# A change to a kernel

A Trainium2 kernel in raw Bass. Each change is traced through the code before it is run; then its result is given, and at the end why.

## The inputs

From the reference program:

~~~python
D_MODEL = 1024
BATCH = 1
SEQ = 256
DEPTH = 4
N_MIXERS = 3
RET_HEADS = 4
RET_DK = D_MODEL // RET_HEADS
RET_DV = 2 * RET_DK
RET_CHUNK = 128
GN_EPS = 1e-5
LRU_WIDTH = (5 * D_MODEL) // 4
LRU_BLOCKS = 10
LRU_BLOCK_DIM = LRU_WIDTH // LRU_BLOCKS
CONV_WIDTH = 4
LRU_C = 8.0
MLA_HEADS = 8
MLA_NOPE = 128
MLA_ROPE = 64
MLA_V = 128
MLA_Q_RANK = 384
MLA_KV_RANK = 256
ATTN_BLOCK = 128
D_FF = 4 * D_MODEL
ROPE_BASE = 10000.0
LN_EPS = 1e-5
RMS_EPS = 1e-6
ALPHA = (2.0 * DEPTH) ** 0.25
BETA = (8.0 * DEPTH) ** -0.25
N_RET = (DEPTH + 2) // 3
N_LRU = (DEPTH + 1) // 3
N_MLA = DEPTH // 3
DEPTH_2 = 1
GRID_W = 64
DILATED_GROUPS = ((128, 1), (512, 4), (2048, 16))
N_GROUPS_A = len(DILATED_GROUPS)
HEADS_PER_GROUP_A = 8
HEAD_DIM_A = 64
N_HEADS_A = N_GROUPS_A * HEADS_PER_GROUP_A
GROUP_WIDTH_A = HEADS_PER_GROUP_A * HEAD_DIM_A
A_QKV_WIDTH = 3 * N_HEADS_A * HEAD_DIM_A
BAND_BLK = 64
N_HEADS_B = 8
N_KV_B = 2
GQA_GROUP_B = N_HEADS_B // N_KV_B
HEAD_DIM_B = 128
def setup_inputs(seed=0):
    out = dict(first_inputs(seed))
    for name, value in second_inputs(seed + 1).items():
        if name != "x":
            out[name + "_2"] = value
    return out
def setup_inputs(seed=0):
    import zlib
    import numpy as np
    out = dict(_drawn_inputs(seed))
    spreads = {}
    factors = {'ret_gn_g': 8.0,
     'lru_conv_b': 8.0,
     'lru_b_a': 8.0,
     'lru_b_x': 8.0,
     'mla_q_norm': 8.0,
     'mla_kv_norm': 8.0,
     'mla_w_uq': 3.061,
     'mix_norm_2': 6.994,
     'b_gate_2': 8.0,
     'q_norm_2': 8.0,
     'k_norm_2': 8.0,
     'ffn2_norm_2': 2.87}
    for name, (base, spread) in spreads.items():
        noise = np.random.default_rng([zlib.crc32(name.encode()), seed]).standard_normal(out[name].shape)
        drawn = base * np.exp(spread * noise) if base else spread * noise
        out[name] = __import__('jax').numpy.asarray(drawn.astype(out[name].dtype))
    for name, factor in factors.items():
        out[name] = (out[name] * factor).astype(out[name].dtype)
    return out
~~~

## The kernel

This version passes the check below. Parts that the changes do not touch are left out, as marked.

~~~python
from contextlib import ExitStack
import numpy as np
import concourse.bass as bass
from concourse import mybir
from concourse.alu_op_type import AluOpType as ALU
F32 = mybir.dt.float32
F32R = mybir.dt.float32r
I32 = mybir.dt.int32
ACT = mybir.ActivationFunctionType
AX_X = mybir.AxisListType.X
P = 128
D = 1024
S = 256
TT = S // P
KD = D // P
# ... lines 16 to 30 left out
B_H, B_KV, B_HD = 8, 2, 128
# ... lines 32 to 55 left out
def slab_widths():
    w, first = [], {}
    for layer in range(DEPTH):
# ... lines 59 to 63 left out
        else:
            w += [SLAB, KD * 192, 3 * 768, SLAB, 3 * 768, SLAB, SLAB]
        first["mlp", layer] = len(w)
        w += [SLAB] * (2 * MLP_B)
    for f in range(2):
        first["ffn", f] = len(w)
        w += [SLAB] + [SLAB, 2 * D] * (FFN_B - 1) + [2 * D]
        if f == 0:
            first["hybrid"] = len(w)
            w += [SLAB] * 21
    return w, first
def program(nc, x, positions, slabs, consts, vecs1, vecs2, gains, qk_gain, rel_bias, out):
    WIDTH, FIRST = slab_widths()
# ... lines 77 to 81 left out
    with ctx:
# ... lines 83 to 95 left out
        ht_both = sb("ht_both", [P, KD, 2, S], F32R)
        ht_hi = ht_both[:, :, 0, :]
        ht_lo = ht_both[:, :, 1, :]
# ... lines 99 to 231 left out
        ob_hi = sb("ob_hi", [P, B_H, S], F32R, ar)
        ob_lo = sb("ob_lo", [P, B_H, S], F32R, ar)
# ... lines 234 to 248 left out
        mrg = b_x[:, :, :].rearrange("p t n -> p (t n)")[:, 0:KD * S].rearrange("p (k s) -> p k s", k=KD)
        mrg_t = sb("mrg_t", [P, 2, S], F32, ar)
        off_w(32, ar)
        mrg_hi = sb("mrg_hi", [P, KD, S], F32R, ar)
        mrg_lo = sb("mrg_lo", [P, KD, S], F32R, ar)
# ... lines 254 to 327 left out
        qr_done = sem("qr_done")
        m_max = sem("m_max")
        m_exp = sem("m_exp")
        m_prob = sem("m_prob")
        mo_hi_ready = sem("mo_hi_ready")
        a_max = sem("a_max")
        a_exp = sem("a_exp")
        a_prob = sem("a_prob")
        oa_hi_ready = sem("oa_hi_ready")
        b_squares = sem("b_squares")
        b_ssq = sem("b_ssq")
        b_std = sem("b_std")
        b_roped = sem("b_roped")
        qk_gain_loaded = sem("qk_gain_loaded")
        b_max = sem("b_max")
        b_prob = sem("b_prob")
        ob_hi_ready = sem("ob_hi_ready")
        gate_ready = sem("gate_ready")
        mrg_done = sem("mrg_done")
        mrg_hi_ready = sem("mrg_hi_ready")
        mrg_lo_ready = sem("mrg_lo_ready")
        out_stored = sem("out_stored")
# ... lines 350 to 355 stand in the diff
        turn_of = [0]
        def take(*key, slot=None, times=1):
            if slot is None:
                slot = turn_of[0] % 4
                turn_of[0] += 1
            ticket[key] = (slot, uses[slot])
            uses[slot] += times
        def take_transposes(n, aligned=False, ahead=False):
            if aligned:
                turn_of[0] += -turn_of[0] % 4
            for t in range(TT):
                for half in range(2):
                    take("tr", n, t, half, slot=4 + half if ahead and t == 1 else None)
        take_transposes(0)
        for layer in range(DEPTH):
            if layer % 3 == 0:
                def take_v(hd):
                    for t in range(TT):
                        take("v", layer, hd, t)
                def take_g(hd):
                    for i in range(2):
                        take("g", layer, 2 * hd + i)
# ... lines 378 to 446 left out
                take("mlp", layer, slot, slot=slot, times=MLP_B)
            take_transposes(2 * layer + 2, aligned=layer == DEPTH - 1)
        for slot in range(2):
            take("ffn", 0, slot, slot=slot, times=FFN_B)
        take_transposes(2 * DEPTH + 1)
        for u in range(6):
            take("aq", 0, u)
        for g in range(A_G):
            take("as", 0, g)
        for i in range(2):
            for t in range(TT):
                take("av", i, t)
        for hd in range(A_H):
            if hd + 1 < A_H:
                for g in range(A_G):
                    take("as", hd + 1, g)
            if hd in BESIDE_A:
                take(*BESIDE_A[hd][0])
            for g in range(A_G):
                take("at", hd, g)
            if hd in BESIDE_A:
                take(*BESIDE_A[hd][1])
# ... lines 469 to 489 stand in the diff
        for slot in range(2):
            take("ffn", 1, slot, slot=slot, times=FFN_B)
        def psum(*key):
            return bank[ticket[key][0]]
        def full(*key):
            slot, n = ticket[key]
            return bank_full[slot], n + 1
        def read(*key):
            slot, n = ticket[key]
            return bank_read[slot], n + 1
        def read_sem(*key):
            return bank_read[ticket[key][0]]
        released = {}
        used_count = 0
        def acc_number(n):
            return n if n < 2 * DEPTH else n - 1
        def ret_slab(layer, name):
            return FIRST["mix", layer] + RET_ORDER.index(name)
        def by_down(slab_list, n):
            nonlocal used_count
            for g in slab_list[:-1]:
                used_count += 1
                released[g] = (slab_used, used_count)
            released[slab_list[-1]] = (acc_full, 2 * acc_number(n) + 2)
        for layer in range(DEPTH):
            g0 = FIRST["mix", layer]
# ... lines 516 to 533 left out
            g0 = FIRST["mlp", layer]
# ... lines 535 to 540 left out
        for f in range(2):
            g0 = FIRST["ffn", f]
# ... lines 543 to 548 left out
        g0 = FIRST["hybrid"]
        for half in range(2):
# ... lines 551 to 555 left out
        for i in range(4):
            released[g0 + 12 + i] = full("gt", 2 * i + 1)
        released[g0 + 16] = full("wa", 3)
        for i in range(2):
            released[g0 + 17 + i] = full("wb", 2 * i + 1)
# ... lines 561 to 570 left out
        for layer in range(DEPTH):
            AFTER_NORM[2 * layer] = FIRST["mlp", layer]
            AFTER_NORM[2 * layer + 1] = FIRST["mix", layer + 1] if layer + 1 < DEPTH else FIRST["ffn", 0]
        AFTER_NORM.update({N_LN: None, N_LN + 1: FIRST["hybrid"], N_LN + 2: FIRST["ffn", 1], N_LN + 3: N_SLABS})
        HALVED = {}
        for f in range(2):
            for b in range(FFN_B):
                HALVED[FIRST["ffn", f] + (0 if b == 0 else 2 * b - 1)] = FFN_B * f + b + 1
        AHEAD = {FIRST["mlp", layer]: layer + 1 for layer in range(DEPTH)}
# ... lines 580 to 582 left out
        for g0, g1 in [(FIRST["mix", layer], FIRST["mlp", layer]) for layer in range(DEPTH)] \
                + [(FIRST["hybrid"], FIRST["ffn", 1])]:
# ... lines 585 to 638 left out
        def _(pool):
# ... lines 640 to 646 left out
            for n in range(N_NORMS):
# ... lines 648 to 687 left out
                ins = nc.gpsimd.tensor_tensor(w_lo[slot][:, 0:half], raw[slot][:, 0:half],
                                              w_hi[slot][:, 0:half].bitcast(F32), ALU.subtract)
# ... lines 690 to 692 left out
                nc.gpsimd.tensor_tensor(w_lo[slot][:, half:], raw[slot][:, half:],
                                        w_hi[slot][:, half:].bitcast(F32), ALU.subtract).then_inc(lo_ready, 1)
        @block.tensor
        def _(pe):
# ... lines 697 to 701 left out
            def pair(ap):
                return ap[:, :].rearrange("p (a s) -> p a s", a=2)
# ... lines 704 to 707 left out
            def need(g):
                pe.wait_ge(lo_ready, g + 1)
# ... lines 710 to 713 left out
            def up_pair(key, g, offsets, kn, kstep, xhi, xlo, i0=0):
                s = g % 2
                wait_free(*key)
                for j, off in enumerate(offsets):
                    for k in range(kn):
                        if xhi is ht_hi:
# ... lines 720 to 724 left out
            def up_one(key, g, j, off, kn, kstep, xhi, xlo):
                s = g % 2
                if j == 0:
                    wait_free(*key)
                for k in range(kn):
                    a = k * kstep + off
                    m = up(psum(*key)[:, j * S:(j + 1) * S], w_hi[s][:, a:a + P], w_lo[s][:, a:a + P],
                           xhi[:, k, :], xlo[:, k, :], k == 0, k == kn - 1)
                if j == 1:
                    m.then_inc(bank_full[ticket[key][0]], 1)
            def tokens(key, g, t, width, kn, kstep, off, xhi, xlo, i0=0):
# ... lines 736 to 739 left out
                for k in range(kn):
                    if xhi is ht_hi:
# ... lines 742 to 822 left out
            def first_hidden_tile(layer, t):
                g = FIRST["mlp", layer]
# ... lines 825 to 827 left out
                for q in range(4):
                    if t == 0:
                        pe.wait_ge(bank_read[q], ticket["mlp", layer, q][1])
                    for k in range(KD):
                        need_ht(k, [t])
                        a = k * 512 + q * P
                        nc.tensor.matmul(pair(bank[q])[:, :, c], w_hi[g % 2][:, a:a + P], ht_both[:, k, :, c],
                                         start=t == 0 and k == 0, stop=False)
            def first_hidden_low(layer):
                g = FIRST["mlp", layer]
                for half in range(2):
                    pe.wait_ge(*((ahead_lo, layer + 1) if half == 0 else (lo_ready, g + 1)))
                    for q in range(4):
                        for k in range(4 * half, 4 * half + 4):
                            a = k * 512 + q * P
                            m = nc.tensor.matmul(bank[q][:, 0:S], w_lo[g % 2][:, a:a + P], ht_hi[:, k, :],
                                                 start=False, stop=k == KD - 1)
# ... lines 845 to 852 left out
            def first_values():
                for q in range(4):
                    if q < 3:
                        pe.wait_ge(quarter_lo, q + 1)
                    else:
                        need(0)
                    for t in range(TT):
# ... lines 860 to 863 left out
                        for k in range(2 * q, 2 * q + 2):
                            need_ht(k, [t])
                            w = slice(k * 512, k * 512 + 512)
                            nc.tensor.matmul(psum(*key)[:, :], ht_hi[:, k, c], w_hi[0][:, w], start=k == 0, stop=False)
                            nc.tensor.matmul(psum(*key)[:, :], ht_hi[:, k, c], w_lo[0][:, w], start=False, stop=False)
                            m = nc.tensor.matmul(psum(*key)[:, :], ht_lo[:, k, c], w_hi[0][:, w], start=False,
                                                 stop=k == KD - 1)
# ... lines 871 to 885 left out
            def retention(layer):
                j = layer // 3
                def slab(name):
                    g = ret_slab(layer, name)
                    need(g)
                    return g
                def gate(hd):
                    g = slab(f"g{hd}")
                    for i in range(2):
                        up_pair(("g", layer, 2 * hd + i), g, (i * 256, i * 256 + P), KD, 512, ht_hi, ht_lo)
                def values(hd):
                    g = slab(f"v{hd}")
                    for t in range(TT):
                        tokens(("v", layer, hd, t), g, t, 512, KD, 512, 0, ht_hi, ht_lo)
# ... lines 900 to 937 left out
                for s in range(4):
                    g = slab("qk"[s // 2] + str(s % 2))
                    for i in range(2):
                        up_pair(("qk", layer, 2 * s + i), g, (i * 256, i * 256 + P), KD, 512, ht_hi, ht_lo)
# ... lines 942 to 967 left out
            def lru(layer):
                g0 = FIRST["mix", layer]
                def branch(s):
                    g = g0 + s + (s > 2)
                    need(g)
                    for i in range(2):
                        up_pair(("lin", 2 * s + i), g, (i * 256, i * 256 + P), KD, 512, ht_hi, ht_lo)
                for s in range(3):
                    branch(s)
                need(g0 + 3)
# ... lines 978 to 989 left out
                def blocks_ready(i):
                    need(g0 + 6 + i)
# ... lines 992 to 1007 left out
            def mla(layer):
                g0 = FIRST["mix", layer]
                def latents(s, t):
                    need(g0 + s)
                    w = 512 if s == 0 else 192
                    tokens(("c", s, t), g0 + s, t, w, KD, w, 0, ht_hi, ht_lo)
# ... lines 1014 to 1028 left out
                def beside(kind, *which):
                    if kind == "qn":
                        i, = which
                        g = g0 + 2 + 2 * (i // 2)
                        need(g)
                        c = i % 2 * 256
                        up_pair(("qn", i), g, (c, c + P), 3, 768, m_chi, m_clo)
                    elif kind == "qr":
                        s, = which
                        need(g0 + 2 + 2 * s)
# ... lines 1039 to 1064 left out
                need(g0 + 3)
# ... lines 1066 to 1118 left out
                def heads_ready(i):
                    need(g0 + 5 + i)
# ... lines 1121 to 1125 left out
            def mlp(layer):
                g0 = FIRST["mlp", layer]
                before = [ticket["mlp", layer, q][1] for q in range(4)]
                par = g0 % 2
                def hidden(b, count, slot):
                    pe.wait_ge(lo_ready, count)
                    for q in range(4):
                        pe.wait_ge(bank_read[q], before[q] + b)
                        for k in range(KD):
# ... lines 1135 to 1138 left out
                            m = nc.tensor.matmul(bank[q][:, 0:S], w_lo[slot][:, a:a + P], ht_hi[:, k, :],
                                                 start=False, stop=k == KD - 1)
                        m.then_inc(bank_full[q], 1)
                def second_hidden():
                    pe.wait_ge(hi_ready, g0 + 2)
                    for q in range(4):
                        pe.wait_ge(bank_read[q], before[q] + 1)
                        for k in range(KD):
# ... lines 1147 to 1150 left out
                    for q in range(4):
                        for k in range(KD):
                            a = k * 512 + q * P
                            m = nc.tensor.matmul(bank[q][:, 0:S], w_lo[1 - par][:, a:a + P], ht_hi[:, k, :],
                                                 start=False, stop=k == KD - 1)
# ... lines 1156 to 1174 left out
            def ffn(f):
                g0 = FIRST["ffn", f]
# ... lines 1177 to 1179 left out
                def hidden(b, count, slot):
                    pe.wait_ge(lo_half, b + (FFN_B * f + 1))
                    for i, n in ((0, n0), (1, n1)):
# ... lines 1183 to 1185 left out
                        for j in range(2):
                            for k in range(KD):
                                need_ht(k)
                                a = i * (SLAB // 2) + k * 256 + j * P
                                m = up(bank[i][:, j * S:(j + 1) * S], w_hi[slot][:, a:a + P],
                                       w_lo[slot][:, a:a + P], ht_hi[:, k, :], ht_lo[:, k, :],
                                       k == 0, k == KD - 1)
# ... lines 1193 to 1211 left out
            def hybrid():
                g0 = FIRST["hybrid"]
                def rows_a(half, u):
                    g = g0 + 5 * half + u // 2
                    need(g)
                    c = u % 2 * 256
                    up_pair(("aq", half, u), g, (c, c + P), KD, 512, ht_hi, ht_lo)
                def values_a(i, t):
                    need(g0 + AV_SLAB[i])
                    tokens(("av", i, t), g0 + AV_SLAB[i], t, 512, KD, 512, 0, ht_hi, ht_lo)
                def rows_b(s, t):
                    need(g0 + 9 + s)
                    tokens(("b", s, t), g0 + 9 + s, t, 512, KD, 512, 0, ht_hi, ht_lo)
                def gates(i):
                    need(g0 + 12 + i // 2)
                    c = i % 2 * 256
                    up_pair(("gt", i), g0 + 12 + i // 2, (c, c + P), KD, 512, ht_hi, ht_lo)
# ... lines 1229 to 1257 left out
                for hd in range(A_H):
# ... lines 1259 to 1262 left out
                    for g in range(A_G):
                        key = ("at", hd, g)
                        wait_free(*key)
                        for kb in range(2):
                            for t in range(TT):
                                o = kb * S + t * P
                                m = nc.tensor.transpose(psum(*key)[:, o:o + P],
                                                        a_p[hd % 2][:, t, g, kb * P:(kb + 1) * P], ident)
                        m.then_inc(bank_full[ticket[key][0]], 1)
                    beside(hd, 1)
                    key = ("ao", hd)
                    wait_free(*key)
                    r = 64 * (hd % 2)
                    if hd == 4:
                        for t in range(TT):
                            pe.wait_ge(*read("av", 2, t))
                    for g in range(A_G):
                        pe.wait_ge(*read("at", hd, g))
                        for kb in range(2):
                            m = nc.tensor.matmul(psum(*key)[r:r + 64, 0:S], a_v[:, kb, g, hd * 64:(hd + 1) * 64],
                                                 a_pt[:, g, kb * S:(kb + 1) * S],
                                                 start=g == 0 and kb == 0, stop=g == A_G - 1 and kb == 1)
# ... lines 1285 to 1291 stand in the diff
                        pe.wait_ge(b_roped, t + 1)
                        for j in range(2):
                            o = j * S + t * P
# ... lines 1295 to 1304 stand in the diff
                                             b_qk[:, B_H + hd // 4, :], start=True, stop=True)
                    m.then_inc(bank_full[ticket[key][0]], 1)
                def branch_a(i):
                    need(g0 + 16)
                    if i == 0:
# ... lines 1310 to 1316 stand in the diff
                    key = ("bp", hd)
                    wait_free(*key)
                    pe.wait_ge(b_prob, hd + 1)
                    for kb in range(2):
                        for t in range(TT):
                            o = kb * S + t * P
# ... lines 1323 to 1335 stand in the diff
                    o = (hd % 2) * S
                    v0 = (B_H + B_KV + hd // 4) * P
                    for kb in range(2):
                        m = nc.tensor.matmul(psum("bo", hd // 2)[:, o:o + S], b_x[:, kb, v0:v0 + P],
# ... lines 1340 to 1347 stand in the diff
                    need(g0 + 17 + s)
                    for i in range(2):
                        up_pair(("wb", 2 * s + i), g0 + 17 + s, (i * 256, i * 256 + P), KD, 512, ob_hi, ob_lo)
                def merged(s):
                    need(g0 + 19 + s)
                    pe.wait_ge(mrg_lo_ready, 2 * s + 2)
                down_end(N_LN + 2, True, slab_used, *((g0 + 19 + s, 4, mrg_hi, mrg_lo, 4 * s, lambda s=s: merged(s))
                                                      for s in range(2)), a_ahead=3, b_ahead=3)
            pe.wait_ge(ident_loaded, 16)
            for t in range(TT):
                pe.wait_ge(x_loaded[t], 16)
                transposes(None, t)
            for layer in range(DEPTH):
                (retention, lru, mla)[layer % 3](layer)
                mlp(layer)
            ffn(0)
            hybrid()
            ffn(1)
        @block.scalar
        def _(act):
            steps = [0]
            split_next = [QUARTERED]
# ... lines 1370 to 1396 left out
            def split_half(half):
                g = split_next[0]
                if half == 0:
                    split_free(g)
                hi_of_half(g, half)
                split_next[0] += half
            def copy_bank(key, dst, width=512):
                act.wait_ge(*full(*key))
                nc.scalar.activation(dst, psum(*key)[:, 0:width], ACT.Copy).then_inc(read_sem(*key), 1)
            def pair(ap):
                return ap[:, :].rearrange("p (a s) -> p a s", a=2)
            def ht_parts(n, tiles=range(TT)):
                for t in tiles:
                    for half in range(2):
                        key = ("tr", n, t, half)
                        act.wait_ge(*full(*key))
                        nc.scalar.activation(ht_hi[:, 4 * half:4 * half + 4, t * P:(t + 1) * P],
# ... lines 1414 to 1448 left out
            def parameters():
                act.wait_ge(set_up, 3)
                act.wait_ge(*full("vec", 0))
                nc.scalar.activation(vec[:, 0:V_ONE], psum("vec", 0)[:, 0:V_ONE], ACT.Copy)\
                    .then_inc(read_sem("vec", 0), 1)
                act.wait_ge(*full("vec", 1))
                nc.scalar.activation(vec[:, V_ONE:V_ONE + V_TWO], psum("vec", 1)[:, 0:V_TWO], ACT.Copy)\
                    .then_inc(read_sem("vec", 1), 1)
                for g in range(A_G):
                    act.wait_ge(*full("bias", g))
                    nc.scalar.activation(brow[:, g, :], psum("bias", g)[0:A_H, :], ACT.Copy)\
                        .then_inc(read_sem("bias", g), 1)
# ... lines 1461 to 1463 left out
            def retention(layer):
                j = layer // 3
                def gate(hd):
                    for i in range(2 * hd, 2 * hd + 2):
                        key = ("g", layer, i)
                        act.wait_ge(*full(*key))
                        nc.scalar.activation(ret_g[:, 2 * i:2 * i + 2, :], pair(psum(*key)), ACT.Silu)\
                            .then_inc(read_sem(*key), 1)
# ... lines 1472 to 1516 left out
            def lru(layer):
                g0 = FIRST["mix", layer]
# ... lines 1519 to 1523 left out
                def gelu(i):
# ... lines 1525 to 1527 left out
                    nc.scalar.activation(lru_gate[:, c:c + 2, :], pair(psum(*key)), ACT.Gelu_apprx_tanh)\
                        .then_inc(read_sem(*key), 1)
                for i in range(5):
                    key = ("lin", i)
                    act.wait_ge(*full(*key))
                    nc.scalar.activation(lru_rec[:, 2 * i:2 * i + 2, 3:S + 3], pair(psum(*key)), ACT.Copy)\
                        .then_inc(read_sem(*key), 1)
# ... lines 1535 to 1539 left out
                split_half(0)
                conv_hi(6)
                conv_hi(7)
                split_half(1)
                conv_hi(8)
                conv_hi(9)
                for n in range(LRU_N):
# ... lines 1547 to 1551 left out
                    ins.then_inc(read_sem(*key), 1)
                    if n in (3, 6):
                        split_half(n // 6)
# ... lines 1555 to 1590 left out
            def mla(layer):
                g0 = FIRST["mix", layer]
# ... lines 1593 to 1643 left out
                for hd in range(MLA_H):
# ... lines 1645 to 1649 left out
                    if hd >= 4:
                        split_half(hd % 2)
                    if hd % 2 == 1:
                        key = ("mo", hd // 2)
                        act.wait_ge(*full(*key))
                        nc.scalar.activation(mo_hi[hd // 4][:, hd % 4 - 1:hd % 4 + 1, :], pair(psum(*key)), ACT.Copy)\
                            .then_inc(mo_hi_ready, 1)
            def mlp(layer):
                g0 = FIRST["mlp", layer]
# ... lines 1659 to 1671 left out
            def ffn(f):
                g0 = FIRST["ffn", f]
                n0 = ticket["ffn", f, 0][1]
                n1 = ticket["ffn", f, 1][1]
                def silu(b):
                    act.wait_ge(bank_full[0], b + (n0 + 1))
                    nc.scalar.activation(ffn_s[:, :, :], pair(bank[0]), ACT.Silu).then_inc(bank_read[0], 1)
# ... lines 1679 to 1694 left out
            def hybrid():
                def rows_a(half, u):
                    key = ("aq", half, u)
                    act.wait_ge(*full(*key))
                    if u < A_G:
                        nc.scalar.activation(a_qk[half][:, 2 * u:2 * u + 2, ::-1], pair(psum(*key)), ACT.Copy,
                                             scale=A_HD ** -0.5).then_inc(read_sem(*key), 1)
                    else:
                        nc.scalar.activation(a_qk[half][:, 2 * u:2 * u + 2, :], pair(psum(*key)), ACT.Copy)\
                            .then_inc(read_sem(*key), 1)
                def values_a(i, t):
# ... lines 1706 to 1708 left out
                    else:
                        act.wait_ge(*full(*key))
                        c = 256 * (i // 2)
                        nc.scalar.activation(a_v[:, t, 0:2, c:c + 256], pair(psum(*key)), ACT.Copy)\
                            .then_inc(read_sem(*key), 1)
                def rows_b(s, t):
                    copy_bank(("b", s, t), b_x[:, t, 512 * s:512 * s + 512])
                def gates(i):
                    key = ("gt", i)
# ... lines 1718 to 1722 left out
                    ins.then_inc(read_sem(*key), 1)
# ... lines 1724 to 1747 left out
                    beside(hd, 0)
                    for g in range(A_G):
                        copy_bank(("at", hd, g), a_pt[:, g, :])
                    if hd > 0:
                        split_one()
                    beside(hd, 1)
                    key = ("ao", hd)
                    r = 64 * (hd % 2)
                    act.wait_ge(*full(*key))
                    nc.scalar.activation(oa_hi[r:r + 64, hd // 2, ::-1], psum(*key)[r:r + 64, 0:S], ACT.Copy)\
                        .then_inc(oa_hi_ready, 1)
                for t in range(TT):
                    for s in range(3):
                        act.wait_ge(*read("b", s, t))
                    nc.scalar.activation((b_t, b_o)[t][:, :, :], b_x[:, t, 0:1280].rearrange("p (h d) -> p h d", h=10),
                                         ACT.Square).then_inc(b_squares, 1)
                for t in range(TT):
                    act.wait_ge(b_ssq, t + 1)
                    nc.scalar.activation(b_ss[:, t, :], b_ss[:, t, :], ACT.Sqrt, bias=eps[:, 1:2], scale=1.0 / B_HD)\
                        .then_inc(b_std, 1)
                for i in range(5):
# ... lines 1769 to 1775 stand in the diff
                    act.wait_ge(b_max, hd + 1)
                    if hd >= 2:
                        act.wait_ge(*full("bp", hd - 2))
                    for t in range(TT):
                        ins = nc.scalar.activation(b_p[hd % 2][:, t, :], psum(*key)[:, t * S:(t + 1) * S], ACT.Exp,
                                                   bias=b_nm[:, hd % 2, t:t + 1], scale=B_SCALE,
                                                   accum_out=b_sum[:, hd % 2, t:t + 1])
                    ins.then_inc(read_sem(*key), 1)
                exps_b(0)
                for hd in range(B_H):
# ... lines 1786 to 1795 stand in the diff
                        nc.scalar.activation(ob_hi[:, hd - 1:hd + 1, :], pair(psum(*key)), ACT.Copy)\
                            .then_inc(ob_hi_ready, 1)
                for branch in range(2):
                    c = slice(KD * branch, KD * branch + KD)
                    for i in range(4 * branch, 4 * branch + 4):
                        act.wait_ge(*read("gt", i))
                    nc.scalar.activation(gate[:, c, :], gate[:, c, :], ACT.Sigmoid).then_inc(gate_ready, 1)
                split_one()
                for s in range(2):
                    for i in range(2):
                        q = 2 * s + i
                        if q == 3:
                            split_one()
                        act.wait_ge(mrg_done, q + 1)
                        nc.scalar.activation(mrg_hi[:, 2 * q:2 * q + 2, :], mrg[:, 2 * q:2 * q + 2, :], ACT.Copy)\
                            .then_inc(mrg_hi_ready, 1)
                    if s == 0:
                        split_one()
            ht_parts(0, [0])
            quarter(0, 0)
            ht_parts(0, [1])
            for q in range(1, 4):
# ... lines 1818 to 1840 left out
            hybrid()
# ... lines 1842 to 1847 left out
        def _(dve):
# ... lines 1849 to 1854 left out
            def split(g, i=0):
# ... lines 1856 to 1858 left out
                if g in AHEAD:
                    dve.wait_ge(hi_ready, g + 1)
                    for half, done in enumerate((ahead_lo, lo_ready)):
                        c = slice(half * SLAB // 2, (half + 1) * SLAB // 2)
                        nc.vector.tensor_tensor(w_lo[slot][:, c], raw[slot][:, c], w_hi[slot][:, c].bitcast(F32),
                                                ALU.subtract).then_inc(done, 1)
                elif g in HALVED:
                    half = SLAB // 2
                    dve.wait_ge(hi_half, i + HALVED[g])
                    nc.vector.tensor_tensor(w_lo[slot][:, 0:half], raw[slot][:, 0:half],
                                            w_hi[slot][:, 0:half].bitcast(F32), ALU.subtract).then_inc(lo_half, 1)
                    dve.wait_ge(hi_ready, i * 2 + (g + 1))
                    nc.vector.tensor_tensor(w_lo[slot][:, half:], raw[slot][:, half:],
                                            w_hi[slot][:, half:].bitcast(F32), ALU.subtract).then_inc(lo_ready, 1)
                elif g in PIPED:
                    for half, (done, n) in enumerate(((piped_half, PIPED[g]), (hi_ready, g + 1))):
                        c = slice(half * SLAB // 2, (half + 1) * SLAB // 2)
                        dve.wait_ge(done, n)
                        ins = nc.vector.tensor_tensor(w_lo[slot][:, c], raw[slot][:, c], w_hi[slot][:, c].bitcast(F32),
                                                      ALU.subtract)
                    ins.then_inc(lo_ready, 1)
                else:
                    dve.wait_ge(hi_ready, i * 2 + (g + 1))
                    nc.vector.tensor_tensor(w_lo[slot][:, 0:w], raw[slot][:, 0:w], w_hi[slot][:, 0:w].bitcast(F32),
                                            ALU.subtract).then_inc(lo_ready, 1)
            def low_half(g, half):
                slot, c = g % 2, slice(half * SLAB // 2, (half + 1) * SLAB // 2)
                ins = nc.vector.tensor_tensor(w_lo[slot][:, c], raw[slot][:, c], w_hi[slot][:, c].bitcast(F32),
                                              ALU.subtract)
# ... lines 1888 to 1894 left out
            def pair(ap):
                return ap[:, :].rearrange("p (a s) -> p a s", a=2)
            def twice(table):
                return table[:, :].unsqueeze(1).to_broadcast([P, 2, S])
            def ht_part(n, t, half):
# ... lines 1900 to 1903 left out
                nc.vector.tensor_tensor(ht_lo[:, c, q], psum(*key)[:, :].rearrange("p (c q) -> p c q", c=4),
                                        ht_hi[:, c, q].bitcast(F32), ALU.subtract).then_inc(read_sem(*key), 1)
# ... lines 1906 to 1909 left out
            def norm_tile(n, t, before=None, early=None):
# ... lines 1911 to 1938 left out
                def centred(c):
                    return nc.vector.scalar_tensor_tensor(h[:, t, c], h[:, t, c], mv[:, t, 0:1], g_tab[:, c],
                                                          ALU.subtract, ALU.mult)
# ... lines 1942 to 1972 left out
            def quarter(g, q):
                slot, c = g % 2, slice(q * QUARTER, (q + 1) * QUARTER)
                dve.wait_ge(*((quarter_hi, 3 * g + q + 1) if q < 3 else (hi_ready, g + 1)))
                nc.vector.tensor_tensor(w_lo[slot][:, c], raw[slot][:, c], w_hi[slot][:, c].bitcast(F32), ALU.subtract)\
# ... lines 1977 to 1992 left out
            def retention(layer):
                j = layer // 3
                g0 = FIRST["mix", layer]
# ... lines 1996 to 1999 left out
                for s in range(4):
                    for i in range(2):
# ... lines 2002 to 2007 left out
                        nc.vector.tensor_tensor(rope_c, pair(psum(*key)), twice(ret_cos), ALU.mult)
                        nc.vector.tensor_tensor(rope_s, pair(psum(*key)), twice(ret_sin), ALU.mult)\
                            .then_inc(read_sem(*key), 1)
                        dve.wait_ge(*read(*key))
                        nc.vector.tensor_tensor(dst[:, hd, 0, :], rope_c[:, 0, :], rope_s[:, 1, :], ALU.subtract)
# ... lines 2013 to 2027 left out
                for hd in range(RET_H):
                    key = ("sc", layer, hd)
                    dve.wait_ge(*full(*key))
                    nc.vector.tensor_tensor(ret_s[:, hd, :], psum(*key)[:, 0:384], decay[:, hd, :], ALU.mult)\
                        .then_inc(read_sem(*key), 1)
                scaled_gate(0)
                def group_norm(hd):
                    for t in range(TT):
# ... lines 2036 to 2043 left out
                        nc.vector.tensor_scalar(ret_y[:, t, :], psum(*key)[:, :], gmv[:, 0:1], grs[:, 0:1],
                                                ALU.subtract, ALU.mult).then_inc(read_sem(*key), 1)
                        dve.wait_ge(*read(*key))
                def gated(hd):
                    for t in range(TT):
# ... lines 2049 to 2052 left out
                        nc.vector.tensor_tensor(ret_t[:, :, :], psum(*key)[:, :].rearrange("p (c q) -> p c q", c=4),
                                                ret_g[:, 4 * hd:4 * hd + 4, q], ALU.mult).then_inc(read_sem(*key), 1)
                        dve.wait_ge(ry_hi_ready, 8 * j + 2 * hd + t + 1)
                        nc.vector.tensor_tensor(ry_lo[hd % 2][:, :, q], ret_t[:, :, :],
                                                ry_hi[hd % 2][:, :, q].bitcast(F32), ALU.subtract)\
# ... lines 2058 to 2075 left out
            def lru(layer):
                g0 = FIRST["mix", layer]
# ... lines 2078 to 2091 left out
                def conv_lo(n):
                    dve.wait_ge(u_hi, n + 1)
                    nc.vector.tensor_tensor(lu_lo[:, n % 6, :], lru_u[:, n, :], lu_hi[:, n % 6, :].bitcast(F32),
                                            ALU.subtract).then_inc(u_lo, 1)
# ... lines 2096 to 2144 left out
                def gated_lo(i):
# ... lines 2146 to 2149 left out
                    nc.vector.tensor_tensor(lu_lo[:, c, :], lru_u[:, a:b, :], lu_hi[:, c, :].bitcast(F32),
                                            ALU.subtract).then_inc(y_lo, 1)
# ... lines 2152 to 2163 left out
            def mla(layer):
                g0 = FIRST["mix", layer]
# ... lines 2166 to 2171 left out
                def latent_chunks(i):
# ... lines 2173 to 2177 left out
                    ins.then_inc(read_sem(*key), 1)
                    dve.wait_ge(*read(*key))
                def latents_lo(i):
                    c = (slice(0, 3), slice(3, 5))[i]
                    dve.wait_ge(c_hi, i + 1)
                    nc.vector.tensor_tensor(m_clo[:, c, :], m_cv[:, c, :], m_chi[:, c, :].bitcast(F32), ALU.subtract)\
# ... lines 2184 to 2197 left out
                nc.vector.tensor_copy(m_x[:, 0, :], psum(*key)[:, 0:S]).then_inc(read_sem(*key), 1)
# ... lines 2199 to 2207 left out
                nc.vector.tensor_tensor(m_xs[:, 0, :], psum(*key)[:, 0:S], mla_sin[:, :], ALU.mult)\
                    .then_inc(read_sem(*key), 1)
# ... lines 2210 to 2216 left out
                def rotated(s):
# ... lines 2218 to 2221 left out
                    nc.vector.tensor_tensor(m_xs[:, :, :], pair(psum(*key)), twice(mla_sin), ALU.mult)\
                        .then_inc(read_sem(*key), 1)
# ... lines 2224 to 2226 left out
                def masked(hd):
# ... lines 2228 to 2232 left out
                    nc.vector.scalar_tensor_tensor(p[:, :], psum(*key)[:, 0:384], MLA_SCALE, causal, ALU.mult, ALU.add)\
                        .then_inc(read_sem(*key), 1)
# ... lines 2235 to 2246 left out
                for hd in range(MLA_H):
# ... lines 2248 to 2254 left out
                    if hd % 2 == 1:
                        key = ("mo", hd // 2)
                        dve.wait_ge(mo_hi_ready, hd // 2 + 1)
                        nc.vector.tensor_tensor(mo_lo[hd // 4][:, hd % 4 - 1:hd % 4 + 1, :], pair(psum(*key)),
                                                mo_hi[hd // 4][:, hd % 4 - 1:hd % 4 + 1, :].bitcast(F32),
                                                ALU.subtract)\
                            .then_inc(read_sem(*key), 1)
            def mlp(layer):
                g0 = FIRST["mlp", layer]
# ... lines 2264 to 2275 left out
                def low(b, slot=0):
                    dve.wait_ge(mid_hi, b + (base + 1))
                    dve.wait_ge(relu_done, b + (base + 1))
                    nc.vector.tensor_tensor(mlp_lo[slot][:, :, :], mlp_sq[:, :, :], mlp_hi[slot][:, :, :].bitcast(F32),
                                            ALU.subtract).then_inc(mid_lo, 1)
# ... lines 2281 to 2298 left out
            def ffn(f):
                g0 = FIRST["ffn", f]
# ... lines 2301 to 2303 left out
                def value(b):
                    dve.wait_ge(bank_full[1], b + (n1 + 1))
                    dve.wait_ge(bank_read[0], b + (n0 + 1))
                    nc.vector.tensor_tensor(ffn_v[:, :, :], pair(bank[1]), ffn_s[:, :, :], ALU.mult)\
                        .then_inc(bank_read[1], 1)
                def low(b, slot=0):
                    dve.wait_ge(ffn_hi_done, b + (base + 1))
                    nc.vector.tensor_tensor(ffn_lo[slot][:, :, :], ffn_v[:, :, :], ffn_hi[slot][:, :, :].bitcast(F32),
                                            ALU.subtract).then_inc(ffn_lo_done, 1)
# ... lines 2313 to 2326 left out
            def hybrid():
                split_one()
                split_one()
                def biased(hd):
# ... lines 2331 to 2334 left out
                    for g in range(A_G):
# ... lines 2336 to 2339 left out
                        nc.vector.tensor_tensor(p[:, :, g, :], pair(psum(*key)), window, ALU.add)\
                            .then_inc(read_sem(*key), 1)
# ... lines 2342 to 2358 left out
                for hd in range(A_H):
# ... lines 2360 to 2368 left out
                    nc.vector.tensor_tensor(oa_lo[r, hd // 2, ::-1], psum(*key)[r, 0:S],
                                            oa_hi[r, hd // 2, ::-1].bitcast(F32), ALU.subtract)\
                        .then_inc(read_sem(*key), 1)
# ... lines 2372 to 2376 left out
                for t in range(TT):
# ... lines 2378 to 2380 left out
                    for hd in range(10):
                        ins = nc.vector.scalar_tensor_tensor(xs[:, hd, :], xs[:, hd, :], b_rs[:, t, hd:hd + 1],
                                                             b_gain[:, hd // B_H, :], ALU.mult, ALU.mult)
# ... lines 2384 to 2387 left out
                    tt = b_t[:, :, :].rearrange("p h (two f) -> p h two f", two=2)
                    oo = b_o[:, :, :].rearrange("p h (two f) -> p h two f", two=2)
                    nc.vector.tensor_tensor(tt[:, :, 0, :], ev[:, :, 0, :], cos, ALU.mult)
                    nc.vector.tensor_tensor(tt[:, :, 1, :], ev[:, :, 1, :], sin, ALU.mult)
                    nc.vector.tensor_tensor(oo[:, :, 0, :], ev[:, :, 0, :], sin, ALU.mult)
                    link(nc.vector.tensor_tensor(oo[:, :, 1, :], ev[:, :, 1, :], cos, ALU.mult))
                    nc.vector.tensor_tensor(ev[:, :, 0, :], tt[:, :, 0, :], tt[:, :, 1, :], ALU.subtract)
                    nc.vector.tensor_tensor(ev[:, :, 1, :], oo[:, :, 0, :], oo[:, :, 1, :], ALU.add)\
                        .then_inc(b_roped, 1)
                    dve.wait_ge(b_roped, t + 1)
                    if t == 0:
                        split_one()
                def maxima(hd):
                    key = ("bs", hd)
                    dve.wait_ge(*full(*key))
                    link(nc.vector.tensor_reduce(b_nm[:, hd % 2, :], pair(psum(*key)), AX_X, ALU.max, negate=True))
                    nc.vector.tensor_scalar(b_nm[:, hd % 2, :], b_nm[:, hd % 2, :], B_SCALE, None, ALU.mult)\
                        .then_inc(b_max, 1)
                def normed_b(hd):
                    p = b_p[hd % 2]
                    dve.wait_ge(*read("bs", hd))
                    link(nc.vector.reciprocal(b_rec[:, hd % 2, :], b_sum[:, hd % 2, :]))
# ... lines 2410 to 2432 stand in the diff
                    dve.wait_ge(gate_ready, 1)
                    dve.wait_ge(*full(*key))
                    nc.vector.tensor_tensor(mrg[:, 2 * i:2 * i + 2, :], pair(psum(*key)), gate[:, 2 * i:2 * i + 2, :],
                                            ALU.mult).then_inc(read_sem(*key), 1)
                split_one()
                for s in range(2):
                    for i in range(2 * s, 2 * s + 2):
                        key = ("wb", i)
                        c = slice(2 * i, 2 * i + 2)
                        dve.wait_ge(gate_ready, 2)
                        dve.wait_ge(*full(*key))
                        if i > 0:
                            dve.wait_ge(mrg_done, i)
                        nc.vector.tensor_tensor(mrg_t[:, :, :], pair(psum(*key)), gate[:, 8 + 2 * i:8 + 2 * i + 2, :],
                                                ALU.mult).then_inc(read_sem(*key), 1)
                        dve.wait_ge(*read(*key))
                        nc.vector.tensor_tensor(mrg[:, c, :], mrg[:, c, :], mrg_t[:, :, :], ALU.add).then_inc(mrg_done, 1)
                        dve.wait_ge(mrg_hi_ready, i + 1)
                        nc.vector.tensor_tensor(mrg_lo[:, c, :], mrg[:, c, :], mrg_hi[:, c, :].bitcast(F32), ALU.subtract)\
                            .then_inc(mrg_lo_ready, 1)
                    split_one()
            ht_parts(0, [0])
# ... lines 2455 to 2467 left out
            link(nc.vector.tensor_scalar(turn[:, :, :], turn[:, :, :], 12582912.0, 12582912.0, ALU.add, ALU.subtract))
# ... lines 2469 to 2492 left out
            hybrid()
# ... lines 2494 to 2524 left out
    for hd in range(RET_H):
# ... lines 2526 to 2612 left out
~~~

## The check

Each version is built for the chip and then run in the instruction-level simulator with its race detector on. The run must end, and the outputs must be finite and agree with the reference within bounds. A version can fail by a data race, a semaphore race, a deadlock, NaN or inf, wrong values, a read of memory that it has not written, or a refusal by the build. The simulator fills memory that was never written with NaN and refuses most reads of bytes that still belong to an earlier tile.

## Change 1, to the kernel above

~~~diff
--- before.py
+++ after.py
@@ -350,6 +350,7 @@
         BESIDE_A = {hd: [("aq", 1, 2 * hd), ("aq", 1, 2 * hd + 1)] for hd in range(3)}
         BESIDE_A[3] = [("av", 2, t) for t in range(TT)]
         BESIDE_A.update({4 + s: [("b", s, t) for t in range(TT)] for s in range(3)})
+        B_FIRST = (4, 0, 1, 2, 3)
         BESIDE_M = {0: [("qn", 2), ("qr", 1)], 1: [("rot", 2)], 2: [("qn", 3), ("mv", 0, 1)], 3: [("mv", 1, 1)]}
         uses = [0] * 8
         ticket = {}
@@ -469,21 +470,21 @@
             take("ao", hd)
         for i in range(5):
             take("gt", i)
-        for i in range(5):
+        for i in B_FIRST:
             take("bt", i)
         take("bs", 0, slot=0)
+        take("gt", 5, slot=4)
         for hd in range(B_H):
             if hd + 1 < B_H:
                 take("bs", hd + 1, slot=(hd + 1) % 2)
             take("bp", hd, slot=2 + hd % 2)
-            if hd < 6 and hd % 2 == 0:
-                take("gt", 5 + hd // 2, slot=(4, 5, 4)[hd // 2])
-            if hd >= 6:
-                take("wa", hd - 6, slot=(5, 4)[hd - 6])
+            if hd in (1, 3):
+                take("gt", 6 + hd // 2, slot=(5, 4)[hd // 2])
+            if hd >= 5:
+                take("wa", hd - 5, slot=(5, 4, 0)[hd - 5])
             if hd % 2 == 0:
                 take("bo", hd // 2, slot=6 + hd // 2 % 2)
-        for i in range(2, 4):
-            take("wa", i, slot=i - 2)
+        take("wa", 3, slot=1)
         for i in range(4):
             take("wb", i, slot=(2, 3, 0, 1)[i])
         take_transposes(2 * DEPTH + 2, aligned=True)
@@ -1285,7 +1286,7 @@
                     m.then_inc(bank_full[ticket[key][0]], 1)
                 for i in range(5):
                     gates(i)
-                for i in range(5):
+                for i in B_FIRST:
                     key = ("bt", i)
                     wait_free(*key)
                     for t in range(TT):
@@ -1295,10 +1296,10 @@
                             hd = 2 * i + j
                             m = nc.tensor.transpose(psum(*key)[:, o:o + P], b_x[:, t, hd * P:(hd + 1) * P], ident)
                     m.then_inc(bank_full[ticket[key][0]], 1)
-                for i in range(5):
-                    pe.wait_ge(*read("bt", i))
                 def score_b(hd):
                     key = ("bs", hd)
+                    pe.wait_ge(*read("bt", B_H // 2))
+                    pe.wait_ge(*read("bt", hd // 2))
                     wait_free(*key)
                     for t in range(TT):
                         m = nc.tensor.matmul(psum(*key)[:, t * S:(t + 1) * S], b_qk[:, hd, t * P:(t + 1) * P],
@@ -1310,7 +1311,12 @@
                         for hd in range(A_H):
                             pe.wait_ge(*read("ao", hd))
                     up_pair(("wa", i), g0 + 16, (i * 256, i * 256 + P), 4, D, oa_hi, oa_lo)
+                def gate_column(c):
+                    i, j = 5 + c // 2, c % 2
+                    need(g0 + 12 + i // 2)
+                    up_one(("gt", i), g0 + 12 + i // 2, j, i % 2 * 256 + j * P, KD, 512, ht_hi, ht_lo)
                 score_b(0)
+                gate_column(0)
                 for hd in range(B_H):
                     if hd + 1 < B_H:
                         score_b(hd + 1)
@@ -1323,13 +1329,10 @@
                             m = nc.tensor.transpose(psum(*key)[:, o:o + P],
                                                     b_p[hd % 2][:, t, kb * P:(kb + 1) * P], ident)
                     m.then_inc(bank_full[ticket[key][0]], 1)
-                    if hd < 6:
-                        g = g0 + 12 + (5 + hd // 2) // 2
-                        need(g)
-                        up_one(("gt", 5 + hd // 2), g, hd % 2, (5 + hd // 2) % 2 * 256 + hd % 2 * P, KD, 512,
-                               ht_hi, ht_lo)
+                    if hd < 5:
+                        gate_column(hd + 1)
                     else:
-                        branch_a(hd - 6)
+                        branch_a(hd - 5)
                     if hd % 2 == 0:
                         wait_free("bo", hd // 2)
                     pe.wait_ge(*read("bp", hd))
@@ -1340,8 +1343,7 @@
                                              b_pt[hd % 2][:, kb * S:(kb + 1) * S], start=kb == 0, stop=kb == 1)
                     if hd % 2 == 1:
                         m.then_inc(bank_full[ticket["bo", hd // 2][0]], 1)
-                for i in range(2, 4):
-                    branch_a(i)
+                branch_a(3)
                 for i in range(4):
                     pe.wait_ge(*read("bo", i))
                 for s in range(2):
@@ -1769,7 +1771,7 @@
                     gates(i)
                     if i % 2 == 1:
                         split_one()
-                for i in range(5):
+                for i in B_FIRST:
                     copy_bank(("bt", i), b_qk[:, 2 * i:2 * i + 2, :].rearrange("p a s -> p (a s)"))
                 def exps_b(hd):
                     key = ("bs", hd)
@@ -1786,10 +1788,10 @@
                     if hd + 1 < B_H:
                         exps_b(hd + 1)
                     copy_bank(("bp", hd), b_pt[hd % 2][:, :])
-                    if hd % 4 >= 2:
-                        split_half(hd % 2)
-                    if hd in (1, 3, 5):
+                    if hd in (0, 2, 4):
                         gates(5 + hd // 2)
+                    if hd in (1, 2, 5, 6):
+                        split_half((hd + 1) % 2 if hd < 3 else hd - 5)
                     if hd % 2 == 1:
                         key = ("bo", hd // 2)
                         act.wait_ge(*full(*key))
@@ -2410,23 +2412,25 @@
                     for t in range(TT):
                         ins = nc.vector.tensor_scalar(p[:, t, :], p[:, t, :], b_rec[:, hd % 2, t:t + 1], None, ALU.mult)
                     ins.then_inc(b_prob, 1)
+                def low_b(i):
+                    key = ("bo", i)
+                    dve.wait_ge(ob_hi_ready, i + 1)
+                    nc.vector.tensor_tensor(ob_lo[:, 2 * i:2 * i + 2, :], pair(psum(*key)),
+                                            ob_hi[:, 2 * i:2 * i + 2, :].bitcast(F32), ALU.subtract)\
+                        .then_inc(read_sem(*key), 1)
                 maxima(0)
                 for hd in range(B_H):
                     normed_b(hd)
                     if hd + 1 < B_H:
                         maxima(hd + 1)
-                    if hd in (0, 1, 3, 4):
-                        g = FIRST["hybrid"] + 15 + hd // 3
-                        half = hd - 3 * (hd // 3)
+                    if hd in (2, 4, 6):
+                        low_b(hd // 2 - 1)
+                    if hd in (0, 1, 2, 3):
+                        g, half = FIRST["hybrid"] + 15 + hd // 2, hd % 2
                         dve.wait_ge(*((piped_half, PIPED[g]) if half == 0 else (hi_ready, g + 1)))
                         low_half(g, half)
                         split_next[0] += half
-                    if hd % 2 == 1:
-                        key = ("bo", hd // 2)
-                        dve.wait_ge(ob_hi_ready, hd // 2 + 1)
-                        nc.vector.tensor_tensor(ob_lo[:, hd - 1:hd + 1, :], pair(psum(*key)),
-                                                ob_hi[:, hd - 1:hd + 1, :].bitcast(F32), ALU.subtract)\
-                            .then_inc(read_sem(*key), 1)
+                low_b(B_H // 2 - 1)
                 split_one()
                 for i in range(4):
                     key = ("wa", i)
~~~

### Trace

1. The hunks in order.
 - Setup: `B_FIRST = (4, 0, 1, 2, 3)`.
 - Tickets: `bt` is taken in that order. `gt` 5 is taken before the head loop in slot 4, `gt` 6 and 7 at hd 1 and 3 in slots 5 and 4. `wa` 0 to 2 go at hd 5, 6, 7 in slots 5, 4, 0, and `wa` 3 in slot 1.
 - PE: `bt` transposes follow `B_FIRST`. The five waits on `read("bt", i)` are replaced by two inside `score_b`.
 - PE: `gate_column(c)` writes half a `gt` bank. Column 0 follows `score_b(0)` and column hd+1 comes in hd 0 to 4.
 - PE: `branch_a(hd - 5)` for hd 5 to 7, then `branch_a(3)`.
 - ACT: `bt` copies follow `B_FIRST`. `gates` runs at hd 0, 2, 4 and `split_half` at hd 1, 2, 5, 6.
 - DVE: `low_b` handles `ob_lo` at hd 2, 4, 6 and after the loop. `low_half` runs at hd 0 to 3.

2. Do tickets and issue order agree in each bank?
 - Slot 0: bs0, bs2, bs4, bs6, wa2, wb2. PE issues bs6 in hd 5 and wa2 in hd 7.
 - Slot 1: bs1, bs3, bs5, bs7, wa3, wb3. Slot 2: bp0, 2, 4, 6, wb0. Slot 3: bp1, 3, 5, 7, wb1.
 - Slot 4: gt5 (columns 0, 1), gt7 (columns 4, 5 in hd 3, 4), wa1 (hd 6).
 - Slot 5: gt6 (columns 2, 3 in hd 1, 2), wa0 (hd 5).
 - Slots 6 and 7: bo0, bo2 and bo1, bo3.
 Every list matches the PE program. The five `bt` keys rotate through slots 0 to 3 in the same `B_FIRST` order on tickets, PE and ACT, so their counts match too.

3. Gate column arithmetic. c=0 gives i=5, j=0, slab g0+14, offset 256. c=1 gives j=1, offset 384. c=2 gives gt6, slab g0+15, offset 0. c=5 gives gt7, j=1, offset 384. `up_one` calls `wait_free` at j=0 and increments at j=1, one increment per ticket. The j=1 `start` clears bits over the whole 2 KiB bank (the Trainium skill, PSUM). Column j=0 has already finished its sum, its data stays, and nothing accumulates on it again. Fine.

4. Does `score_b` read `b_qk` rows not yet copied? It reads row `hd` and row `B_H + hd // 4`, that is 8 or 9. ACT writes rows 2i and 2i+1 for `bt` i. Rows 8, 9 come from `bt` 4, awaited by `read("bt", B_H // 2)`, and row hd by `read("bt", hd // 2)`. For hd=0 these are 4 and 0, for hd=3 they are 4 and 1, for hd=7 they are 4 and 3. Each wait precedes the matmul.

5. What else did the removed five waits protect? Bank reuse: bs0 in slot 0 and bs1 in slot 1 may follow a `bt` still being copied. `score_b` and the `bp` block each call `wait_free(*key)` on their own ticket, which counts that `bt`. ACT issues all five `bt` copies before `exps_b(0)`, so these waits need nothing from later work. Can another increment meet a `read("bt", ..)` wait early? The next use of that bank starts only after `wait_free` on the `bt` read, so count n+1 can only be the `bt` copy. Closed.

6. Slab 15 for gt6. PE hd 1 needs `lo_ready` for g0+15. DVE does half 0 at hd 0 and half 1 at hd 1, after `maxima(2)`, which needs bs2. PE issues `score_b(2)` at the start of hd 1, before the gate column. ACT's `split_one` at gates i=3 is the hi part that counts for this slab, before the exponentials. No cycle.

7. Slab 16 is split one head earlier. ACT hd 1 calls `split_half((1 + 1) % 2)`, half 0, and hd 2 calls half 1. Are slab 14's weights still being read? `released[g0 + 12 + i] = full("gt", 2 * i + 1)` makes slab 14 free at gt5 full, now PE hd 0. `split_half` runs `split_free(g)` at half 0, whose body is left out. `released` holds the new ticket. DVE hd 2 waits `piped_half` before writing `w_lo` half 0 and hd 3 waits `hi_ready` before half 1, so both follow that release. PE needs slab 16 in hd 5. Closed.

8. Slab 17: ACT hd 5 and 6 give halves hd-5 = 0 and 1. Slab 15 is released by gt7 full, issued by PE in hd 4. DVE's `split_next` passes 15 and 16 inside the loop and reaches 17 for the following `split_one`; ACT then reaches 18. The counters end where they ended before.

9. Can the three queues lock?
 - ACT hd 0: `exps_b(1)`, copy bp0, then `gates(5)` waits gt5. PE issues column 1 right after bp0 and before it waits on `read("bp", 0)`. Runs.
 - ACT hd 2 waits gt6, issued in PE hd 2 after bp2. bp2 needs `b_prob` 3 from `normed_b(2)`, which precedes the new `low_b(0)`.
 - DVE hd 2: `low_b(0)` waits `ob_hi_ready` 1, from ACT hd 1 after bo0. PE finishes bo0 in hd 1, needing slab 15 from DVE hd 1. `low_half(16, 0)` waits ACT hd 1. Runs.
 - DVE hd 3: `hi_ready` for 16 comes from ACT hd 2, which needs PE hd 2 and `maxima(3)` in DVE hd 2.
 - DVE hd 6: `low_b(2)` waits bo2, PE hd 5, behind `branch_a(0)`, which needs slab 16 from DVE hd 3. ACT hd 5 first does slab 17 half 0, released in PE hd 4.
 - The last `low_b(3)` waits ACT hd 7, PE hd 7. `branch_a(2)` there needs bs6 read, done in ACT hd 5. Runs.

10. Banks 6 and 7 are read later by DVE. bo2 calls `wait_free` at PE hd 4; bo0's read comes from `low_b(0)` in DVE hd 2. bo3 at PE hd 6 waits on `low_b(1)` in DVE hd 4. Neither DVE point waits on those PE points. ACT's read of the same bank comes first, through `ob_hi_ready`, so no bank conflict.

11. `low_b` indices: i=0..3 at hd 2, 4, 6 and the end, slices 0:2 to 6:8, waits 1 to 4. PE waits on all four `read("bo", i)` before `wb` uses `ob_lo`. Complete.

12. `b_p`, `b_pt`, `b_sum`, `b_nm`: did the old DVE wait at odd hd protect them? ACT writes `b_p[hd % 2]` after `full("bp", hd - 2)`. It copies `b_pt[hd % 2]` after full bp(hd), issued behind the bo matmul of hd-2; matmuls complete in program order (the Trainium skill, TensorE). `b_sum` for head hd+2 waits `b_max` hd+3, behind `normed_b(hd)` on DVE. `b_nm` is rewritten by `maxima(hd+1)` only after `normed_b(hd)` waited on `read("bs", hd)`, later than head hd-1's exponentials. None used the moved wait.

13. `mrg` lies over `b_x`: its 2048 columns cover tile 0 fully, V at 1280 to 1535 included. `wa` is now full from hd 5. Could DVE write `mrg` while PE still reads V? The `wa` loop follows `low_b(B_H // 2 - 1)`, whose `ob_hi_ready` 4 follows full bo3, the last V read. Closed. `branch_a(0)` also keeps its waits on every `read("ao", hd)`.

14. `gate` columns of gt5, gt6 and gt7 are written one head earlier. Where `gate` lies is left out. Columns of gt0 to gt4 were already written before `bt`, and the sigmoid still waits on all eight reads.

15. Weighing: no fault found. The riskiest new access is the PE read of `b_qk` after the general wait is gone, closed by `pe.wait_ge(*read("bt", B_H // 2))` and `pe.wait_ge(*read("bt", hd // 2))`. Next is `mrg` over V, closed by the final `low_b`. The remaining doubt sits in left-out helpers such as `split_free` and the arena layout. The forecast is a pass.

Verdict before the run: it passes the check (chance of passing: 91 in 100).

### Result

The version passed the check. It also gave the right result on a Trainium2 chip.

## Why change 1 passed

A near version deadlocked:

~~~text
DeadlockException: Deadlock detected!
simulate(): machine quiescent with 44 timeline(s) still parked — deadlock:
  core 0 I-11265: parked on SemWait { wait: SyncWait { sync_type: semaphore, id: 125, ant_name: Some("bank_full7"), wait_mode: sem_ge_imm, wait_value: Some(4), wait_reg: None }, receive_overhead_ns: 8 }
  core 0 I-13554: parked on SemWait { wait: SyncWait { sync_type: semaphore, id: 206, ant_name: Some("ob_hi_ready"), wait_mode: sem_ge_imm, wait_value: Some(4), wait_reg: None }, receive_overhead_ns: 7 }
[cut]
~~~

From that version to this one:

~~~diff
--- before.py
+++ after.py
@@ -482,10 +482,10 @@
                 take("gt", 6 + hd // 2, slot=(5, 4)[hd // 2])
             if hd >= 5:
-                take("wa", hd - 5, slot=(5, 4, 5)[hd - 5])
+                take("wa", hd - 5, slot=(5, 4, 0)[hd - 5])
             if hd % 2 == 0:
                 take("bo", hd // 2, slot=6 + hd // 2 % 2)
-        take("wa", 3, slot=0)
+        take("wa", 3, slot=1)
         for i in range(4):
-            take("wb", i, slot=(1, 2, 3, 0)[i])
+            take("wb", i, slot=(2, 3, 0, 1)[i])
         take_transposes(2 * DEPTH + 2, aligned=True)
         for slot in range(2):
~~~

The tightest place is `branch_a(2)`, which PE now issues in head 7 before the `bo` matmuls that complete `bo` 3. `take("wa", hd - 5, slot=(5, 4, 0)[hd - 5])` gives it bank 0, whose previous user is `bs` 6. ACT reads that bank in `exps_b(6)` during head 5, so `wait_free` can pass.

The near version used `(5, 4, 5)`, so `wa` 2 had to wait for the read of `wa` 0 in bank 5. Only DVE's `wa` loop does that read, after `low_b(B_H // 2 - 1)`. That call waits for `ob_hi_ready` 4, which ACT gives after full `bo` 3, and those matmuls stand behind `branch_a(2)` on PE: a cycle.

The message shows two sides of it. DVE is parked on `ob_hi_ready` at 4 (I-13554). The wait on `bank_full7` at 4 (I-11265) is likely ACT's wait for `bo` 3, which has slot 7. PE's own park is cut from the message.

The deciding rule comes from the code: a bank's next user waits for the previous user's read, and that read must not depend on work queued behind the waiting instruction.

`wa` 3 in bank 1 follows `bs` 7, read in ACT head 6, and `wb` uses (2, 3, 0, 1).

The trace in hindsight. The forecast was right. Step 9 decided it: "`branch_a(2)` there needs bs6 read, done in ACT hd 5", resting on the bank lists of step 2. Both recount correctly. Step 15 ranked the `b_qk` read and `mrg` over V as the main risks; the near run shows that the bank of `wa` 2 was just as delicate.

Step 6 inferred from the order of splits that `split_one` at i=3 serves slab 15. Steps 7 and 8 relied on the left-out `split_free`, and step 14 on the unseen place of `gate`. The simulator pass settles those doubts for the check, and the correct chip result agrees.

To carry over. When matmul groups are moved ahead of others in the PE queue and given new banks, find for each the previous user of its bank, and check that the engine that reads it does not first need a result queued behind the moved group.
